# A change to a kernel

A Trainium2 kernel in Tile. Each change is traced through the code before it is run; then its result is given, and at the end why.

## The inputs

From the reference program:

~~~python
D_MODEL = 1024
BATCH = 1
SEQ = 256
DEPTH = 2
GRID_W = 64
PLE_DIM = 256
EPS = 1e-6
GLA_HEADS = 4
GLA_DK = 128
GLA_DV = 256
GLA_KEY = GLA_HEADS * GLA_DK
GLA_VAL = GLA_HEADS * GLA_DV
GLA_RANK = 16
GLA_TAU = 16.0
GLA_CHUNK = 64
ATTN_HEADS = 8
ATTN_KV_HEADS = 2
HEAD_DIM = 128
ATTN_Q = ATTN_HEADS * HEAD_DIM
ATTN_KV = ATTN_KV_HEADS * HEAD_DIM
Q_BLOCK = 128
ROPE_THETA = 10000.0
ROPE_AXIS_DIM = HEAD_DIM // 2
FFN_HIDDEN = -(-8 * D_MODEL // (3 * 256)) * 256
IN_SPLITS = (GLA_KEY, GLA_KEY, GLA_VAL, GLA_VAL, GLA_RANK, GLA_RANK,
             ATTN_Q, ATTN_KV, ATTN_KV, D_MODEL, D_MODEL)
IN_WIDTH = sum(IN_SPLITS)
kernel_name = "hybrid_gla_axialrope_gqa_encoder"
_drawn_inputs = setup_inputs
def setup_inputs(seed: int = 0) -> dict:
    key = jax.random.key(seed)
    ks = jax.random.split(key, 24)
    f32 = jnp.float32
    def w(k, shape, fan_in):
        return jax.random.normal(k, shape, f32) * (fan_in ** -0.5)
    def gain(k, shape):
        return 1.0 + 0.05 * jax.random.normal(k, shape, f32)
    return {
        "x": jax.random.normal(ks[0], (BATCH, SEQ, D_MODEL), f32),
        "p": jax.random.normal(ks[1], (DEPTH, BATCH, SEQ, PLE_DIM), f32),
        "g_mix_pre": gain(ks[2], (DEPTH, D_MODEL)),
        "w_in": w(ks[3], (DEPTH, D_MODEL, IN_WIDTH), D_MODEL),
        "w_alpha_up": w(ks[4], (DEPTH, 2, GLA_RANK, GLA_KEY), GLA_RANK),
        "b_alpha": 1.0 + 0.1 * jax.random.normal(ks[5], (DEPTH, 2, GLA_KEY), f32),
        "g_gla_out": gain(ks[6], (DEPTH, GLA_DV)),
        "g_q_norm": gain(ks[7], (DEPTH, HEAD_DIM)),
        "g_k_norm": gain(ks[8], (DEPTH, HEAD_DIM)),
        "w_o_gla": w(ks[9], (DEPTH, GLA_VAL, D_MODEL), GLA_VAL),
        "w_o_attn": w(ks[10], (DEPTH, ATTN_Q, D_MODEL), ATTN_Q),
        "w_out": w(ks[11], (DEPTH, D_MODEL, D_MODEL), D_MODEL),
        "g_mix_post": gain(ks[12], (DEPTH, D_MODEL)),
        "g_ffn_pre": gain(ks[13], (DEPTH, D_MODEL)),
        "w_ffn_in": w(ks[14], (DEPTH, D_MODEL, 2 * FFN_HIDDEN), D_MODEL),
        "w_ffn_out": w(ks[15], (DEPTH, FFN_HIDDEN, D_MODEL), FFN_HIDDEN),
        "g_ffn_post": gain(ks[16], (DEPTH, D_MODEL)),
        "w_ple_proj": w(ks[17], (DEPTH, PLE_DIM, D_MODEL), PLE_DIM),
        "w_ple_gate": w(ks[18], (DEPTH, D_MODEL, D_MODEL), D_MODEL),
        "g_ple_post": gain(ks[19], (DEPTH, D_MODEL)),
    }
def setup_inputs(seed=0):
    import zlib
    import numpy as np
    out = dict(_drawn_inputs(seed))
    spreads = {}
    factors = {'g_q_norm': 6.007, 'g_k_norm': 6.474}
    for name, (base, spread) in spreads.items():
        noise = np.random.default_rng([zlib.crc32(name.encode()), seed]).standard_normal(out[name].shape)
        drawn = base * np.exp(spread * noise) if base else spread * noise
        out[name] = __import__('jax').numpy.asarray(drawn.astype(out[name].dtype))
    for name, factor in factors.items():
        out[name] = (out[name] * factor).astype(out[name].dtype)
    return out
~~~

## The kernel

This version passes the check below. Parts that the changes do not touch are left out, as marked.

~~~python
import math
from contextlib import ExitStack, nullcontext
from itertools import chain
import concourse.bass as bass
import concourse.tile as tile
from concourse import mybir
from concourse._compat import with_exitstack
from concourse.masks import make_identity
F32 = mybir.dt.float32
F32R = mybir.dt.float32r
BF16 = mybir.dt.bfloat16
AF = mybir.ActivationFunctionType
ALU = mybir.AluOpType
AX = mybir.AxisListType
P = 128
T = 256
D = 1024
DEPTH = 2
EPS = 1e-6
SCRATCH = 1024
AHEAD, EMPTY, EMPTY_FIRST = 400, 100, 1600
WAIT, WAIT_FIRST, WAIT_NEXT, WAIT_H, WAIT_FFN, WAIT_MIX = 6, 4, 9, 5, 4, 3
W = dict(r=5, z=6, s0=4, s=3, s1=9, o0=1, o=1, k=4, q=3, a0=1, a1=4, a2=4, a3=1, g=6)
STEPS_FIRST = "00 10 01 11 02 12 03 13".split()
STEPS = "00 01 02 10 03 11 12 13".split()
HIDDEN = 2816
NBLK = HIDDEN // 256
FFN = "uu12u34u5u67" "uo12o34o5o67" "poo12o345o67"
PLAIN, PAIRS = (4, 5, 10), (2, 6, 8)
OUT = (0, 1, 2, 3, 4, 5, 10, 6, 7, 8, 9)
WAIT_PAIR, WAIT_LAST = 9, (3, 4)
UNIT = 2112
RQ = ((0, 288), (288, 672), (672, 1056))
C_GQ, C_GK, C_GV, C_GG, C_RA = 0, 512, 1024, 2048, 3072
C_AQ, C_AK, C_GA, C_GB = 3104, 4128, 4640, 5664
@with_exitstack
def trunk_kernel(ctx: ExitStack, tc: tile.TileContext, a: dict, out: bass.AP):
    nc = tc.nc
    PSUM = bass.MemoryType.PSUM
    cp = ctx.enter_context(tc.tile_pool(name="cp", bufs=1))
    rawp = ctx.enter_context(tc.tile_pool(name="rawp", bufs=2))
    wp = ctx.enter_context(tc.tile_pool(name="wp", bufs=4))
    bigp = ctx.enter_context(tc.tile_pool(name="bigp", bufs=9))
    b4p = ctx.enter_context(tc.tile_pool(name="b4p", bufs=10))
    smp = ctx.enter_context(tc.tile_pool(name="smp", bufs=4))
    accp = ctx.enter_context(tc.tile_pool(name="accp", bufs=8, space=PSUM))
    uid = [0]
    part = ["start"]
    def nm(s):
        uid[0] += 1
        return f"{s}_{part[0]}_{uid[0]}"
    def big(dt=F32):
        return bigp.tile([P, 2048], dt, tag="big", name=nm("big"))
    def mid(dt=F32):
        return b4p.tile([P, 1024], dt, tag="mid", name=nm("mid"))
    def acc():
        return accp.tile([P, 512], F32, tag="acc", name=nm("acc"))
    def aux():
        return accp.tile([P, 512], F32, tag="acc", name=nm("aux"))
    def t512():
        return smp.tile([P, 512], F32, tag="t512", name=nm("t512"), bufs=5)
    def small(n, tag, bufs=None):
        return smp.tile([P, n], F32, tag=tag, name=nm(tag), **({"bufs": bufs} if bufs else {}))
    def mm(o, lhsT, rhs, start, stop):
        return nc.tensor.matmul(o, lhsT, rhs, start=start, stop=stop)
    def mm3(o, l, r, start, stop):
        (lh, ll), (rh, rl) = l, r
        mm(o, lh, rh, start, False)
        mm(o, lh, rl, False, False)
        mm(o, ll, rh, False, stop)
    def vmul(out, in0, in1):
        nc.vector.tensor_tensor(out=out, in0=in0, in1=in1, op=ALU.mult)
    def vsub(out, in0, in1):
        nc.vector.tensor_tensor(out=out, in0=in0, in1=in1, op=ALU.subtract)
    def split(hi, lo, src):
        nc.scalar.copy(hi, src)
        vsub(lo, src, hi.bitcast(F32))
    h = cp.tile([P, 2, D], F32, tag="h", name="h")
    line = {}
    def on(e, f, *args, **kw):
        with tc.issue_after(line[e].ins) if e in line else nullcontext():
            line[e] = f(*args, **kw)
    grow = mid()[0:1, :]
    on("dma", nc.sync.dma_start, grow, a["g_mix_pre"][0].unsqueeze(0))
    def load_x(hf):
        for j in range(2):
            c = slice(j * 512, (j + 1) * 512)
            on("dma", nc.sync.dma_start, h[:, hf, c], a["x"][0, hf * P : (hf + 1) * P, c])
    ident = cp.tile([P, P], F32, tag="ident", name="ident")
    make_identity(nc, ident)
    neghalf = cp.tile([P, 8], F32, tag="neghalf", name="neghalf")
    nc.gpsimd.memset(neghalf, -0.5)
    def unit(w, kh, c0):
        return lambda t: [
            (
                t[:, :2048].rearrange("p (k c) -> p k c", c=512),
                w[kh * 512 : (kh + 1) * 512, c0 : c0 + 512].rearrange("(k p) c -> p k c", p=P),
            )
        ]
    def unit_gate_up(w, kh, b):
        return lambda t: [
            (
                t[:, :2048].rearrange("p (k c) -> p k c", c=512)[:, :, s * 256 : (s + 1) * 256],
                w[kh * 512 : (kh + 1) * 512, s * HIDDEN + b * 256 : s * HIDDEN + (b + 1) * 256].rearrange(
                    "(k p) c -> p k c", p=P
                ),
            )
            for s in range(2)
        ]
    def unit_rows(w, n, c0=0, c1=D, parts=1):
        if parts == 2:
            return lambda t: [
                (t[:, k * (c1 - c0) : (k + 1) * (c1 - c0)], w[(2 * n + k) * P : (2 * n + k + 1) * P, c0:c1])
                for k in range(2)
            ]
        return lambda t: [
            (
                t[:, : 2 * (c1 - c0)].rearrange("p (k c) -> p k c", k=2),
                w[n * 256 : (n + 1) * 256, c0:c1].rearrange("(k p) c -> p k c", p=P),
            )
        ]
    plan = []
    for l in range(DEPTH):
        w = a["w_in"][l]
        plan += [unit_rows(w, n, C_RA, C_RA + 1056, 2 if l + n == 0 else 1) for n in range(4)]
        for c0 in (C_AK, C_GQ, C_GK, C_GV, C_GV + 512, C_GG, C_GG + 512, C_GA, C_GA + 512, C_GB, C_GB + 512):
            plan += [unit(w, kh, c0) for kh in range(2)]
        for j in range(2):
            for wo in (a["w_o_gla"][l], a["w_o_attn"][l]):
# ... lines 130 to 137 left out
        for x in FFN.replace("p", ""):
            if x == "1":
                pair = pairs.pop(0)
            plan.append(plains.pop(0) if x == "u" else outs.pop(0) if x == "o" else (pair, int(x)))
        plan += outs
        plan += [unit_rows(a["w_ple_proj"][l], 0)]
        plan += [unit(a["w_ple_gate"][l], kh, j * 512) for kh in range(2) for j in range(2)]
    class Load:
        def __init__(self, make, own=None, waits=False):
            self.make, self.own, self.waits, self.raw, self.n = make, own, waits, None, 0
        def start(self):
            if self.own:
                self.raw = self.own()
            else:
                self.raw = rawp.tile([P, UNIT], F32, tag="raw", name=nm("raw"))
            return self.make(self.raw)
    class Stream:
        def __init__(self, depth):
# ... lines 156 to 158 left out
            for item in plan:
                if callable(item):
                    x = Load(item)
                    self.loads.append(x)
                    self.jobs.append(lambda x=x: self.plain(x))
                else:
                    units, n = item
                    if n == 1:
                        b11, b12, b21, b22 = units
                        x, z = (Load(b, lambda tag=tag: self.lent(tag), tag == "wh") for b, tag in ((b11, "wh"), (b12, "wl")))
                        y, q = Load(b22, big), Load(b21)
                        pairs[id(units)] = x, y, z, q
                        self.loads += [x, y, z]
                    if n == 5:
                        self.loads.append(q)
                    self.jobs.append(lambda p=pairs[id(units)], n=n: self.step(n, *p))
        def lent(self, tag):
            if tag == "wh":
                self.held += 1
                self.lend = False
            return wp.tile([P, UNIT], F32R, tag=tag, name=nm("lent")).bitcast(F32)
        def load(self, between=lambda: None):
            self.room += 1
            self.start(between)
        def start(self, between=lambda: None):
            while self.loads and (self.lend or not self.loads[0].waits) and (self.loads[0].own or self.room):
                x = self.loads.pop(0)
                self.room -= not x.own
                moves = x.start()
                for dst, src in moves:
                    if self.open:
                        nc.sync.dma_start(dst, src)
                    else:
                        on("dma", nc.sync.dma_start, dst, src)
                    between()
                x.n = sum(math.prod(dst.shape[1:]) for dst, _ in moves)
        def put(self, x, parts=2):
            wh = wp.tile([P, UNIT], F32R, tag="wh", name=nm("wh"))
            wl = wp.tile([P, UNIT], F32R, tag="wl", name=nm("wl"))
            self.ready.append((wh, wl))
            self.held += 1
            cuts = [slice(j * x.n // parts, (j + 1) * x.n // parts) for j in range(parts)]
            return [(wh[:, c], wl[:, c], x.raw[:, c]) for c in cuts]
        def pieces(self):
            return self.jobs.pop(0)()
        def plain(self, x):
            return self.put(x)
        def made(self, x):
            for piece in self.put(x):
                split(*piece)
        def step(self, n, x, y, z, q):
            c = slice(0, 2048)
            if n == 1:
                self.made(x)
                nc.vector.tensor_tensor(out=x.raw[:, c], in0=x.raw[:, c], in1=z.raw[:, c], op=ALU.add)
            elif n == 2:
                self.made(y)
                nc.vector.tensor_tensor(out=z.raw[:, c], in0=z.raw[:, c], in1=y.raw[:, c], op=ALU.add)
            elif n == 3:
                self.made(x)
                nc.vector.tensor_tensor(out=x.raw[:, c], in0=x.raw[:, c], in1=y.raw[:, c], op=ALU.add)
            elif n == 4:
                self.made(z)
            elif n == 5:
                self.made(x)
                nc.vector.tensor_tensor(out=x.raw[:, c], in0=x.raw[:, c], in1=q.raw[:, c], op=ALU.add)
            elif n == 6:
                self.made(q)
            else:
                self.load()
                self.made(x)
                self.held -= 1
                self.lend = True
        def fill(self):
            while self.open and self.held < self.depth and self.jobs:
                pieces = self.jobs.pop(0)()
                for piece in pieces or ():
                    split(*piece)
                if pieces:
                    self.load()
        def take(self):
            self.fill()
            return self.ready.pop(0)
        def done(self, n=1):
            self.held -= n
            self.start()
            self.fill()
    ws = Stream(4)
    def gain(v, t, n):
        nc.sync.dma_start(t[:, :n], v.unsqueeze(0).broadcast_to([P, n]))
        return t[:, :n]
    class Task:
        def __init__(self, gen, name, group=None):
            self.gen, self.name, self.left, self.over, self.group = gen, name, 0, False, group
            tasks.append(self)
            self.go()
        def go(self):
            kept, part[0] = part[0], self.name
            self.left = next(self.gen, None)
            part[0] = kept
            if self.left is None:
                self.over = True
                tasks.remove(self)
        def need(self):
            while not self.over:
                self.go()
    tasks = []
    def tick():
        for t in list(tasks):
            t.left -= 1
            if t.left <= 0:
                t.go()
    class Split:
        def __init__(self):
            self.t = {}
            self.makers = {0: [], 1: []}
        def at(self, k, n, t0, tn):
            if k // 4 not in self.t:
                self.t[k // 4] = big(F32R).rearrange("p (k s t) -> p k s t", s=2, t=T)
            t = self.t[k // 4]
            return [t[:, k % 4 : k % 4 + n, s, t0 : t0 + tn] for s in range(2)]
        def need(self, hf, k=None):
            kept = []
            for t in self.makers[hf]:
                if k is None or t.group in (None, k // 4):
                    t.need()
                else:
                    kept.append(t)
            self.makers[hf] = kept
        def put(self, src, k, n, t0, tn):
            split(*self.at(k, n, t0, tn), src.rearrange("p (k t) -> p k t", t=tn))
        def tok(self, k, hf):
            return [t[:, 0, :] for t in self.at(k, 1, hf * P, P)]
        def all(self, k):
            return [t[:, 0, :] for t in self.at(k, 1, 0, T)]
    def transpose_in(sp, src, k, n, hf, plain=None):
        ps = aux()
        for i in range(n):
            nc.tensor.transpose(ps[:, i * P : (i + 1) * P], src[:, i * P : (i + 1) * P], ident)
        with tc.high_priority(AHEAD):
            sp.put(ps[:, : n * P], k, n, hf * P, P)
        if plain is not None:
            nc.scalar.copy(plain, ps[:, : n * P])
    last_pow = [None]
    def in_turn():
        return tc.issue_after(last_pow[0].ins) if last_pow[0] is not None else nullcontext()
    def inv_sqrt(t, n, mul, add):
        with in_turn():
            nc.gpsimd.tensor_scalar(out=t, in0=t, scalar1=mul, scalar2=add, op0=ALU.mult, op1=ALU.add)
        last_pow[0] = nc.gpsimd.tensor_tensor(out=t, in0=t, in1=neghalf[:, :n], op=ALU.pow)
    last_square = [None]
    def row_rstd(parts, behind=None):
        ss, junk = small(3, "ss"), t512()
        for j, src in enumerate(parts):
            n = src.shape[-1]
            if j == 2 and behind is not None:
                last_square[0] = nc.vector.scalar_tensor_tensor(
                    out=junk[:, :n], in0=src, scalar=1.0 / 1024.0, in1=src, op0=ALU.mult, op1=ALU.mult,
                    accum_out=ss[:, j : j + 1],
                )
            else:
                with tc.issue_after(behind.ins) if j and behind is not None else nullcontext():
                    last_square[0] = nc.scalar.activation(
                        junk[:, :n], src, AF.Square, scale=1.0 / 32.0, accum_out=ss[:, j : j + 1]
                    )
        r = small(1, "rstd")
        with in_turn():
            if len(parts) == 3:
                nc.gpsimd.tensor_tensor(out=ss[:, 0:1], in0=ss[:, 0:1], in1=ss[:, 1:2], op=ALU.add)
            nc.gpsimd.tensor_scalar(
                out=r, in0=ss[:, 0:1], scalar1=ss[:, len(parts) - 1 : len(parts)], scalar2=EPS,
                op0=ALU.add, op1=ALU.add,
            )
        last_pow[0] = nc.gpsimd.tensor_tensor(out=r, in0=r, in1=neghalf[:, 0:1], op=ALU.pow)
        return r
    def scale_gain(out, in0, r, g):
        nc.vector.scalar_tensor_tensor(out=out, in0=in0, scalar=r, in1=g, op0=ALU.mult, op1=ALU.mult)
    def halves(t):
        return [t[:, j * 512 : (j + 1) * 512] for j in range(2)]
    def turn_in(sp, x, hf, wait, plain=None):
        def turn():
            yield wait
            for j, y in enumerate(halves(x)):
                transpose_in(sp, y, 4 * j, 4, hf, plain and plain[j])
        sp.makers[hf].append(Task(turn(), part[0]))
    def pre_norm(g, hf, sp, wait=WAIT, plain=None):
        x, gs = halves(h[:, hf, :]), halves(g)
        with tc.high_priority(AHEAD):
            xn = mid()
            r = row_rstd(x)
            for j, y in enumerate(halves(xn)):
                scale_gain(y, x[j], r, gs[j])
        turn_in(sp, xn, hf, wait, plain)
    def post_norm_add(parts, g, hf, behind=None, store=None):
        with tc.high_priority(AHEAD):
            yt = mid()
            r = row_rstd(parts, behind)
            cuts, c = [], 0
            for src in parts:
                cuts.append(slice(c, c + src.shape[-1]))
                c += src.shape[-1]
            for j, (src, c) in enumerate(zip(parts, cuts)):
                with tc.issue_after(last_square[0].ins) if j and len(parts) == 3 and behind is not None else nullcontext():
                    vmul(yt[:, c], src, g[:, c])
            for c in cuts if store else (slice(0, 512), slice(512, 1024)):
                x = h[:, hf, c]
                nc.vector.scalar_tensor_tensor(out=x, in0=yt[:, c], scalar=r, in1=x, op0=ALU.mult, op1=ALU.add)
                if store:
                    store(c)
    def amode(o, sp, hf, k0, w, first, last, c0=0):
        wh, wl = (t[:, :2048].rearrange("p (k c) -> p k c", c=512)[:, :, c0 : c0 + o.shape[-1]] for t in w)
        sp.need(hf, k0)
        for k in range(4):
            mm3(o, sp.tok(k0 + k, hf), (wh[:, k, :], wl[:, k, :]), first and k == 0, last and k == 3)
            if k % 2 and (k == 3 or o.shape[-1] == 512):
                tick()
    def wmode(os_, sp, k0, w, first, last):
        wh, wl = (t[:, :2048].rearrange("p (k c) -> p k c", c=512) for t in w)
        for hf in range(2):
            sp.need(hf, k0)
        for f in range(4):
            o = os_[f // 2][:, (f % 2) * T : (f % 2 + 1) * T]
            s = slice(f * P, (f + 1) * P)
            for k in range(4):
                mm3(
                    o, (wh[:, k, s], wl[:, k, s]), sp.all(k0 + k),
                    first and k == 0 and f % 2 == 0, last and k == 3 and f % 2 == 1,
                )
            tick()
    def times(o, act, first=True):
        wh, wl = (t[:, :2048].rearrange("p (k c) -> p k c", c=512) for t in ws.take())
        for k in range(4):
            (ah, al), h, lo = act(k), wh[:, k, :], wl[:, k, :]
            for n, (x, y) in enumerate(((ah, h), (ah, lo), (al, h))):
                nc.tensor.matmul(
                    o, x, y, start=first and k + n == 0, stop=k == 3 and n == 2, skip_group_check=not first
                )
            if k % 2:
                tick()
        ws.done()
    def sums(x):
        made = []
        def make():
# ... lines 402 to 409 left out
            for s in (a12, a22, a21, s2):
                parts = halves(mid(F32R))
                split(*parts, s)
                made.append([p.rearrange("p (k t) -> p k t", t=P) for p in parts])
                yield 1
        return made, Task(make(), part[0])
    def seven(sp, forms, gated):
        made, task = forms
        quad = lambda hf, j: lambda k: sp.tok(4 * j + k, hf)
        form = lambda i: lambda k: [p[:, k, :] for p in made[i]]
        def add(out, x, y):
            nc.vector.tensor_tensor(out=out, in0=x, in1=y, op=ALU.add)
        (p1, v), (p3, p7) = (halves(mid()) for _ in range(2))
        c11 = acc()
        times(c11, quad(0, 0))
        nc.scalar.copy(p1, c11)
        yield
        task.need()
        o = acc()
        times(o, form(0))
        nc.scalar.copy(p3, o)
        yield
        p5 = acc()
        times(p5, form(1))
        yield
        o = acc()
        times(o, form(2))
        nc.scalar.copy(p7, o)
        yield
        o = acc()
        times(o, form(3))
        vsub(v, o, p1)
# ... lines 442 to 453 left out
    def project_t(sp):
        o = [acc(), acc()]
        for kh in range(2):
            wmode(o, sp, kh * 4, ws.take(), kh == 0, kh == 1)
            ws.done()
        return o
    def project(sp):
        o = [acc(), acc()]
        for kh in range(2):
            w = ws.take()
            for hf in range(2):
                amode(o[hf], sp, hf, kh * 4, w, kh == 0, kh == 1)
            ws.done()
        return o
    def by_half(sp, then):
        us = {}
        for hf in range(2):
            o = [acc(), acc()]
            if hf == 1:
                o = [o[0], o[1][:, 0:256], acc()[:, 0:256]]
            for kh in range(2):
                for j in range(2):
                    if hf == 0:
                        us[kh, j] = ws.take()
                for j, t in enumerate(o):
                    amode(t, sp, hf, kh * 4, us[kh, min(j, 1)], kh == 0, kh == 1, 256 * (j == 2))
                    if hf == 1 and j != 1:
                        ws.done()
            then(hf, o)
    def rope_tables(l):
        ropes = []
        tab = mid()
        cosT, sinT = (tab[:, i * 256 : (i + 1) * 256].rearrange("p (s d) -> p s d", d=P) for i in range(2))
        nc.sync.dma_start(cosT, a["rope_cos"].rearrange("(s p) d -> p s d", p=P))
        nc.sync.dma_start(sinT, a["rope_sin"].rearrange("(s p) d -> p s d", p=P))
        for i, gname in enumerate(("g_q_norm", "g_k_norm")):
            gn = gain(a[gname][l], tab[:, 512 + i * P : 512 + (i + 1) * P], P)
            rt = small(512, f"rope{i}", 1)
            ct, sn = (t.rearrange("p (s d) -> p s d", d=P) for t in (rt[:, 0:256], rt[:, 256:512]))
            nc.gpsimd.tensor_tensor(out=ct, in0=cosT, in1=gn.unsqueeze(1).broadcast_to([P, 2, P]), op=ALU.mult)
            quad = lambda t: t.rearrange("p (x y i) -> p x y i", x=2, y=2)
            for y in range(2):
                for hf in range(2):
                    nc.gpsimd.tensor_tensor(
                        out=quad(sn[:, hf, :])[:, :, y, :],
                        in0=quad(sinT[:, hf, :])[:, :, y, :],
                        in1=quad(gn)[:, :, 1 - y, :],
                        op=ALU.mult,
                    )
            ropes.append((ct, sn))
        return ropes
    def up_weights(l):
        up = mid()[0:81, :].rearrange("p (d c) -> p d c", d=2)
        wup = mid(F32R)[0:81, :].rearrange("p (d c) -> p d c", d=2)
        nc.gpsimd.memset(up, 0.0)
        for r in (0, 32, 64):
            nc.sync.dma_start(up[r : r + 16], a["w_alpha_up"][l].rearrange("d r c -> r d c"))
            nc.sync.dma_start(up[r + 16 : r + 17], a["b_alpha"][l].unsqueeze(0))
        nc.scalar.copy(wup, up)
        vsub(wup[64:81], up[64:81], wup[64:81].bitcast(F32))
        return wup
    ones = mid()[0:1, 0:P]
    nc.gpsimd.memset(ones, 1.0)
    load_x(0)
    x1 = [lambda: load_x(1)]
    ws.load(lambda: x1 and x1.pop()())
    ws.load()
    unit_a, unit_b = ws.pieces()
    warm, gps = accp.tile([P, 512], F32, tag="acc", name="warm"), [aux(), aux()]
    def warm_up(n):
        for _ in range(n):
            on("pe", nc.tensor.transpose, warm[:, 0:P], ident, ident)
    warm_up(6)
    for dst, src in zip(gps, halves(grow)):
        on("pe", mm, dst, ones, src, True, True)
    warm_up(3)
    uT = Split()
    ss, rs, xn = [small(2, "ss") for _ in range(2)], [small(1, "rstd") for _ in range(2)], [mid(), mid()]
    hv = lambda hf, j: h[:, hf, j * 512 : (j + 1) * 512]
    def square(hf, j):
        on("act", nc.scalar.activation, t512(), hv(hf, j), AF.Square, scale=1.0 / 32.0, accum_out=ss[hf][:, j : j + 1])
    def rstd(hf):
        on("pool", nc.gpsimd.tensor_scalar,
           out=rs[hf], in0=ss[hf][:, 0:1], scalar1=ss[hf][:, 1:2], scalar2=EPS, op0=ALU.add, op1=ALU.add)
        on("pool", nc.gpsimd.tensor_tensor, out=rs[hf], in0=rs[hf], in1=neghalf[:, 0:1], op=ALU.pow)
        last_pow[0] = line["pool"]
    def normed(hf, k, n):
        c, cg = slice(k * P, (k + n) * P), slice(k % 4 * P, (k % 4 + n) * P)
        on("dve", nc.vector.scalar_tensor_tensor, out=xn[hf][:, c], in0=h[:, hf, c], scalar=rs[hf],
           in1=gps[k // 4][:, cg], op0=ALU.mult, op1=ALU.mult)
    def split_here(hi, lo, src):
        on("act", nc.scalar.copy, hi, src)
        on("dve", nc.vector.tensor_tensor, out=lo, in0=src, in1=hi.bitcast(F32), op=ALU.subtract)
    def turned(hf, k, n):
        ps = aux()
        for i in range(n):
            on("pe", nc.tensor.transpose, ps[:, i * P : (i + 1) * P], xn[hf][:, (k + i) * P : (k + i + 1) * P], ident)
        split_here(*uT.at(k, n, hf * P, P), ps[:, : n * P].rearrange("p (k t) -> p k t", t=P))
    def start():
        square(0, 0)
        square(0, 1)
        rstd(0)
        normed(0, 0, 2)
        split_here(*unit_a)
        square(1, 0)
        turned(0, 0, 2)
        normed(0, 2, 2)
        warm_up(4)
        square(1, 1)
        rstd(1)
        split_here(*unit_b)
        ws.load()
        normed(1, 0, 4)
        unit_c, unit_d = ws.pieces()
        yield 3
        turned(1, 0, 2)
        split_here(*unit_c)
        turned(0, 2, 2)
        split_here(*unit_d)
        turned(1, 2, 2)
        ws.load()
        for hf in range(2):
            normed(hf, 4, 4)
        yield 2
        for piece in ws.pieces():
            split_here(*piece)
        ws.load()
        ws.open = True
        ws.fill()
        yield WAIT_FIRST
        for hf in range(2):
            turned(hf, 4, 4)
    Task(start(), part[0])
    keep = cp.tile([P, 512], BF16, tag="keep", name="keep")
    nc.gpsimd.memset(keep, 1.0)
    nc.gpsimd.memset(keep.rearrange("p (c t) -> p c t", t=P)[:, :, 0:1], 0.0)
    raT = cp.tile([81, 2, T], F32R, tag="raT", name="raT")
    last_act, wup_next = None, None
    for l in range(DEPTH):
        part[0] = f"{l}rq"
        after_start = tc.issue_after(line["dma"].ins) if l == 0 else nullcontext()
        if l == 0:
            with after_start:
                ropes = rope_tables(0)
            wup = up_weights(0)
        if last_act is not None:
            with tc.issue_after(last_act.ins):
                lntab = nc.scalar.preload_act_table_set("natural_log_exp_and_others")
        else:
            lntab = nc.scalar.preload_act_table_set("natural_log_exp_and_others")
        def rope(src, n, tabs, hf, dst):
            ct, sn = tabs
            t2 = t512()
            hv = lambda t: t[:, : n * P].rearrange("p (h d) -> p h d", d=P)
            vmul(hv(dst), hv(src), ct[:, hf, :].unsqueeze(1).broadcast_to([P, n, P]))
            quad = lambda t: t.rearrange("p h (x y i) -> p h x y i", x=2, y=2)
            vmul(
                quad(hv(t2)),
                quad(hv(src))[:, :, :, ::-1, :],
                quad(sn[:, hf, :].unsqueeze(1)).broadcast_to([P, n, 2, 2, 32]),
            )
            nc.vector.tensor_tensor(out=hv(dst), in0=hv(dst), in1=hv(t2), op=ALU.add)
        def head_ss(src, n, junk, ss):
            for i in range(n):
                s = slice(i * P, (i + 1) * P)
                nc.scalar.activation(junk[:, s], src[:, s], AF.Square, accum_out=ss[:, i : i + 1])
        def put_ranks(o, hf):
            r = t512()[:, 0:192].rearrange("p (d r) -> p d r", d=2)
            nc.gpsimd.memset(r, 0.0)
            for c in (16, 80):
                nc.gpsimd.memset(r[:, :, c : c + 1], 1.0)
            src = o[:, 0:32].rearrange("p (d r) -> p d r", d=2)
            with tc.high_priority(EMPTY):
                nc.vector.tensor_copy(r[:, :, 0:16].bitcast(F32R), src)
                vsub(r[:, :, 32:48].bitcast(F32R), src, r[:, :, 0:16])
                nc.vector.tensor_copy(r[:, :, 64:80], r[:, :, 0:16])
            yield W["r"]
            ps = aux()
            for d in range(2):
                nc.tensor.transpose(ps[0:81, d * P : (d + 1) * P], r[:, d, 0:81], ident)
            nc.vector.tensor_copy(
                raT[:, :, hf * P : (hf + 1) * P], ps[0:81, 0 : 2 * P].rearrange("p (d t) -> p d t", d=2)
            )
        qrs, qss, ranks = [], [], []
        us = []
        for hf in range(2):
            qrs.append(mid())
            qss.append(small(8, "qss", 2))
        def put_q(hf, b, o):
            qr, ss = qrs[hf], qss[hf]
            with tc.high_priority(EMPTY if l else EMPTY_FIRST):
                if b == 0:
                    ranks.append(Task(put_ranks(o, hf), part[0]))
                c0, c1 = RQ[b]
                lo = 32 if b == 0 else 0
                n, hd = (c1 - c0 - lo) // P, max(c0 - 32, 0) // P
                src, dst = o[:, lo : c1 - c0], qr[:, hd * P : (hd + n) * P]
                head_ss(src, n, dst, ss[:, hd : hd + n])
                inv_sqrt(ss[:, hd : hd + n], n, 1.0, P * EPS)
                rope(src, n, ropes[0], hf, dst)
        def rq_step(o, hf, b, u):
            c0, c1 = RQ[b]
            uT.need(hf)
            for k in range(2):
                s = slice(k * 1056 + c0, k * 1056 + c1)
                mm3(
                    o[:, : c1 - c0], uT.tok(2 * u + k, hf), [t[:, s] for t in us[u]],
                    u == 0 and k == 0, u == 3 and k == 1,
                )
            tick()
        steps = [(int(x[0]), b, int(x[1])) for x in (STEPS if l else STEPS_FIRST) for b in range(3)]
        o = {}
        for n, (hf, b, u) in enumerate(steps):
            if u == len(us):
                us.append(ws.take())
            if (hf, b) not in o:
                o[hf, b] = acc()
            rq_step(o[hf, b], hf, b, u)
            if all(s[2] != u for s in steps[n + 1 :]):
# ... lines 673 to 678 left out
        def keys(o):
            krs = []
            for hf in range(2):
                with tc.high_priority(EMPTY):
# ... lines 683 to 686 left out
                    rope(o[hf], 2, ropes[1], hf, kr)
                    s = slice(hf * 256, (hf + 1) * 256)
                    split(avh[:, s], avl[:, s], o[hf][:, 256:512])
                    for i in range(2):
                        s = slice(i * P, (i + 1) * P)
                        nc.vector.tensor_scalar(
                            out=kr[:, s], in0=kr[:, s], scalar1=ss[:, i : i + 1], scalar2=None, op0=ALU.mult
                        )
                krs.append(kr)
            for hf in range(2):
                yield W["k"]
                ps = aux()
                for i in range(2):
                    s = slice(i * P, (i + 1) * P)
                    nc.tensor.transpose(ps[:, s], krs[hf][:, s], ident)
                kv = lambda t: t.rearrange("p (g t) -> p g t", t=T)[:, :, hf * P : (hf + 1) * P]
                split(kv(kTh), kv(kTl), ps[:, 0:256].rearrange("p (g t) -> p g t", t=P))
        keys = Task(keys(project(uT)), f"{l}kv")
        aT = Split()
        last_exp = [None]
        def softmax(g, hf, q):
            qh, ql, sc = q
            pr_ = mid().rearrange("p (h k) -> p h k", k=T)
            for b in range(2):
                s_ps = aux()
                for i in range(2):
                    hs = slice((2 * b + i) * P, (2 * b + i + 1) * P)
                    gs = slice(g * T, (g + 1) * T)
                    mm3(s_ps[:, i * T : (i + 1) * T], (qh[:, hs], ql[:, hs]), (kTh[:, gs], kTl[:, gs]), True, True)
                mx = small(2, "mx")
                nc.vector.tensor_reduce(
                    out=mx, in_=s_ps.rearrange("p (h k) -> p h k", k=T), axis=AX.X, op=ALU.max
                )
                nc.vector.scalar_tensor_tensor(
                    out=mx, in0=mx, scalar=-1.0, in1=sc[:, 2 * b : 2 * b + 2], op0=ALU.mult, op1=ALU.mult
                )
                sm = small(2, "sm")
                for i in range(2):
# ... lines 725 to 728 left out
                    )
                nc.vector.reciprocal(sm, sm)
                for i in range(2):
                    hd = 2 * b + i
                    nc.vector.tensor_scalar(
                        out=pr_[:, hd, :], in0=pr_[:, hd, :], scalar1=sm[:, i : i + 1], scalar2=None, op0=ALU.mult
                    )
            return pr_
        def turn_p(pr_):
            res = []
            for s in range(2):
                ps = aux()
                for i in range(4):
                    nc.tensor.transpose(ps[:, i * P : (i + 1) * P], pr_[:, i, s * P : (s + 1) * P], ident)
                pT = halves(mid(F32R))
                split(pT[0], pT[1], ps)
                res.append(pT)
            return res
        def attend(g):
            qs = []
            for hf in range(2):
                yield W["q"]
                ps = aux()
                for i in range(4):
                    hd = 4 * g + i
                    nc.tensor.transpose(ps[:, i * P : (i + 1) * P], qrs[hf][:, hd * P : (hd + 1) * P], ident)
                qh, ql = halves(mid(F32R))
                split(qh, ql, ps)
                qs.append((qh, ql, qss[hf][:, 4 * g : 4 * g + 4]))
            keys.need()
# ... lines 759 to 763 left out
            for hf in range(2):
                pT = turn_p(prs[hf])
                yield W["a2"]
                o = aux()
                for s in range(2):
                    vs = slice(s * 256 + g * P, s * 256 + (g + 1) * P)
                    mm3(o, (avh[:, vs], avl[:, vs]), pT[s], s == 0, s == 1)
                aT.put(o, 4 * g, 4, hf * P, P)
                yield W["a3"]
        def attention():
            for g_ in range(2):
                part[0] = f"{l}at{g_}"
                yield from attend(g_)
        attention = Task(attention(), f"{l}at")
        for hf in range(2):
            aT.makers[hf].append(attention)
        part[0] = f"{l}gqk"
        ws.depth = 3
        qk = big().rearrange("p (x h t) -> p x h t", x=2, t=T)
        for x in range(2):
            o = project_t(uT)
            for i in range(2):
                dst = qk[:, x, 2 * i : 2 * i + 2, :]
                src = o[i].rearrange("p (h t) -> p h t", t=T)
                if x == 0:
                    nc.scalar.activation(dst, src, AF.Copy, bias=0.0, scale=P**-0.5)
                else:
                    nc.scalar.copy(dst, src)
        part[0] = f"{l}gla"
        sc = []
        c128 = lambda t: t.rearrange("p (c t) -> p c t", t=P)
        ops = {}
        def decays(pr):
            for d in range(2):
                z = aux()
                for i in range(2):
                    hd = slice((2 * pr + i) * P, (2 * pr + i + 1) * P)
                    mm(z[:, i * T : (i + 1) * T], wup[:, d, hd], raT[:, d, :], True, True)
                (t0, t1), t2 = halves(mid()), t512()
                with tc.issue_after(lntab.ins):
                    nc.scalar.activation(t0, z, AF.Abs)
                nc.scalar.activation(t0, t0, AF.Exp, scale=-1.0)
                nc.scalar.activation(t0, t0, AF.Ln, bias=1.0)
                nc.vector.scalar_tensor_tensor(
                    out=t1, in0=z, scalar=0.0, in1=t0, op0=ALU.min, op1=ALU.subtract
                )
                step = 1 if d == 0 else -1
                nc.vector.tensor_tensor_scan(
                    out=t0[:, ::step], data0=keep, data1=t1[:, ::step], initial=0.0, op0=ALU.mult, op1=ALU.add
                )
                mid_, end = (63, 127) if d == 0 else (64, 0)
                own, far = (0, 1) if d == 0 else (1, 0)
                vsub(c128(t1), c128(t0), c128(t0)[:, :, mid_ : mid_ + 1].broadcast_to([P, 4, P]))
                nc.scalar.activation(t2, t1, AF.Exp, scale=1.0 / 16.0)
                eq, ek = small(2, "eq"), small(2, "ek")
                nc.scalar.activation(eq, c128(t0)[:, far::2, mid_], AF.Exp, scale=1.0 / 16.0)
                nc.scalar.activation(ek, c128(t1)[:, own::2, end], AF.Exp, scale=1.0 / 16.0)
                nc.scalar.activation(t0, t1, AF.Exp, scale=-1.0 / 16.0)
                hp = slice(2 * pr, 2 * pr + 2)
                flat = lambda t: t.rearrange("p h t -> p (h t)")
                vmul(t2, flat(qk[:, 0, hp, :]), t2)
                vmul(t0, flat(qk[:, 1, hp, :]), t0)
                qf, kf = c128(t1[:, 0:256]), c128(t1[:, 256:512])
                vmul(qf, c128(t2)[:, far::2, :], eq.unsqueeze(2).broadcast_to([P, 2, P]))
                vmul(kf, c128(t0)[:, own::2, :], ek.unsqueeze(2).broadcast_to([P, 2, P]))
                ops[pr, d] = (c128(t2), c128(t0), qf, kf)
# ... lines 830 to 854 left out
        on = big().rearrange("p (s c) -> p s c", s=2)
# ... lines 856 to 895 left out
        v.extend(
            wp.tile([P, UNIT], F32R, tag=tag, name=nm("v"))[:, :2048].rearrange("p (s c) -> p s c", s=2)
# ... lines 898 to 910 left out
        def out_gate():
            while not (gla.over and attention.over):
                yield 1
            for hf in range(2):
                sg = mid()
                with tc.issue_after(last_exp[0].ins):
                    nc.scalar.activation(sg, gg[:, hf, :], AF.Sigmoid)
                for j, t in enumerate(halves(sg)):
                    s = slice(j * 512, (j + 1) * 512)
                    vmul(t, t, gg[:, hf, s])
                    vmul(t, t, on[:, hf, s])
                turn_in(gT, sg, hf, W["g"])
# ... lines 923 to 935 left out
        for j in range(2):
            for br, src in enumerate((gT, aT)):
                for hf, o in enumerate(project(src)):
                    sl = [s[:, hf, j * 512 : (j + 1) * 512] for s in sgate]
                    vmul(sl[br], o, sl[br])
                    if br == 1:
                        nc.vector.tensor_tensor(out=sl[0], in0=sl[0], in1=sl[1], op=ALU.add)
                        def turn(src=sl[0], j=j, hf=hf):
                            yield WAIT_MIX
                            transpose_in(mixT, src, 4 * j, 4, hf)
# ... lines 946 to 953 left out
        def after_out(hf, o):
            post_norm_add(o, gpost, hf)
            pre_norm(gpre, hf, u2, plain=plain[hf])
# ... lines 957 to 959 left out
        us = [[ws.take() for _ in range(2)] for _ in range(2)]
        def turned(src, k, n, hf, wait=WAIT_FFN):
            def turn():
                yield wait
                transpose_in(hid, src, k, n, hf)
            hid.makers[hf].append(Task(turn(), part[0], k // 4))
        for hf in range(2):
# ... lines 967 to 979 left out
        def block(b):
            sg = t512()
            o = [acc(), acc()]
            for kh in range(2):
# ... lines 984 to 987 left out
                if kh == 1:
                    for hf in range(2):
                        c = slice(hf * 256, (hf + 1) * 256)
                        nc.scalar.activation(sg[:, c], o[hf][:, 0:256], AF.Silu)
                        vmul(sg[:, c], o[hf][:, 256:512], sg[:, c])
                    def turn():
                        yield WAIT_FFN
                        ps = aux()
                        for k in range(2):
                            for hf in range(2):
                                nc.tensor.transpose(
                                    ps[:, k * T + hf * P : k * T + (hf + 1) * P],
                                    sg[:, hf * 256 + k * P : hf * 256 + (k + 1) * P], ident,
                                )
                        with tc.high_priority(AHEAD):
                            hid.put(ps, 2 * b, 2, 0, T)
# ... lines 1004 to 1007 left out
        def pair(b):
            def gated(hf, gate, up):
                sg = t512()
                nc.scalar.activation(sg, gate, AF.Silu)
                vmul(sg, up, sg)
                turned(sg, 2 * b, 4, hf, WAIT_LAST[hf] if b == PAIRS[-1] else WAIT_PAIR)
            return seven(u2, forms, gated)
# ... lines 1015 to 1028 left out
        def turn_p_in():
            yield 16
            ps = aux()
            for k in range(2):
                for hf in range(2):
                    nc.tensor.transpose(
                        ps[:, k * T + hf * P : k * T + (hf + 1) * P], pin[:, hf, k * P : (k + 1) * P], ident
                    )
            split(pT[0], pT[1], ps.rearrange("p (k t) -> p k t", t=T))
# ... lines 1038 to 1056 left out
        ws.lend = False
# ... lines 1058 to 1063 left out
        for hf in range(2):
# ... lines 1065 to 1074 left out
        for hf in range(2):
# ... lines 1076 to 1108 left out
        uT = nxt
        wup = wup_next
_INS = [
# ... lines 1112 to 1115 left out
def _rope_tables():
    import numpy as np
    t = np.arange(T)
    inv = (np.float32(10000.0) ** (-np.arange(0, 64, 2, dtype=np.float32) / np.float32(64))).astype(np.float32)
    pos = np.stack([t // 64, t % 64], axis=1).astype(np.float32)
    ang = (pos[:, :, None] * inv[None, None, :]).astype(np.float32)
    c, s = np.cos(ang), np.sin(ang)
    cos = np.stack([c, c], axis=2).reshape(T, P).astype(np.float32)
    sin = np.stack([-s, s], axis=2).reshape(T, P).astype(np.float32)
    return cos, sin
def kernel(**inputs):
# ... lines 1127 to 1135 left out
    for name, arr in named:
        arr = _np.ascontiguousarray(arr)
        arrays[f"in_{name}_dram"] = arr
        aps[name] = nc.dram_tensor(
            f"in_{name}_dram", arr.shape, _mybir.dt.from_np(arr.dtype), kind="ExternalInput"
        ).ap()
    out = nc.dram_tensor("out_0_dram", (1, T, D), _mybir.dt.float32, kind="ExternalOutput").ap()
# ... lines 1143 to 1147 left out
~~~

## The check

Each version is built for the chip and then run in the instruction-level simulator with its race detector on. The run must end, and the outputs must be finite and agree with the reference within bounds. A version can fail by a data race, a semaphore race, a deadlock, NaN or inf, wrong values, a read of memory that it has not written, or a refusal by the build. The simulator fills memory that was never written with NaN and refuses most reads of bytes that still belong to an earlier tile. Tile gives a tile its slot at its first write; tiles of one tag take their slots in the order in which the code first writes them, while other ready work may be reordered; a deadlock over slots is found when the kernel is built. The race detector takes semaphore waits and drains, with what follows from them, as order. Queue order serves between TensorE's matmuls and transposes, except in the row-tile case below; on another engine it does not order a compute instruction's write after an earlier compute instruction's read, whatever the distance. It also counts as data races, when nothing orders them, two engines on one PSUM bank and 32-partition quadrant, reads included; two matmuls from different row tiles of one tiling mode into one bank and quadrant; and two Pool instructions in which different Q7 cores both read or both write the same 16 partitions, the cores being counted from each operand's start partition. A wait on an engine's compute instruction covers its earlier compute instructions. Most reads of SBUF or PSUM bytes last written under another tensor's name are refused, padding included.

## Change 1, to the kernel above

~~~diff
--- before.py
+++ after.py
@@ -80,8 +80,12 @@
     def on(e, f, *args, **kw):
         with tc.issue_after(line[e].ins) if e in line else nullcontext():
             line[e] = f(*args, **kw)
-    grow = mid()[0:1, :]
-    on("dma", nc.sync.dma_start, grow, a["g_mix_pre"][0].unsqueeze(0))
+    keep = cp.tile([P, 512], BF16, tag="keep", name="keep")
+    on("dve", nc.vector.memset, keep, 1.0)
+    on("dve", nc.vector.memset, keep.rearrange("p (c t) -> p c t", t=P)[:, :, 0:1], 0.0)
+    gmix = mid()
+    def load_gain(c0, c1):
+        on("dma", nc.sync.dma_start, gmix[:, c0:c1], a["g_mix_pre"][0, c0:c1].unsqueeze(0).broadcast_to([P, c1 - c0]))
     def load_x(hf):
         for j in range(2):
             c = slice(j * 512, (j + 1) * 512)
@@ -512,21 +516,18 @@
         nc.scalar.copy(wup, up)
         vsub(wup[64:81], up[64:81], wup[64:81].bitcast(F32))
         return wup
-    ones = mid()[0:1, 0:P]
-    nc.gpsimd.memset(ones, 1.0)
     load_x(0)
-    x1 = [lambda: load_x(1)]
-    ws.load(lambda: x1 and x1.pop()())
+    load_gain(0, 256)
+    load_x(1)
     ws.load()
-    unit_a, unit_b = ws.pieces()
-    warm, gps = accp.tile([P, 512], F32, tag="acc", name="warm"), [aux(), aux()]
+    load_gain(256, 1024)
+    ws.load()
+    (ah, al, a_raw), (bh, bl, b_raw) = ws.pieces()
+    warm = accp.tile([P, 512], F32, tag="acc", name="warm")
     def warm_up(n):
         for _ in range(n):
-            on("pe", nc.tensor.transpose, warm[:, 0:P], ident, ident)
-    warm_up(6)
-    for dst, src in zip(gps, halves(grow)):
-        on("pe", mm, dst, ones, src, True, True)
-    warm_up(3)
+            on("pe", mm, warm, keep[:, 0:P], keep, True, True)
+    warm_up(13)
     uT = Split()
     ss, rs, xn = [small(2, "ss") for _ in range(2)], [small(1, "rstd") for _ in range(2)], [mid(), mid()]
     hv = lambda hf, j: h[:, hf, j * 512 : (j + 1) * 512]
@@ -538,39 +539,45 @@
         on("pool", nc.gpsimd.tensor_tensor, out=rs[hf], in0=rs[hf], in1=neghalf[:, 0:1], op=ALU.pow)
         last_pow[0] = line["pool"]
     def normed(hf, k, n):
-        c, cg = slice(k * P, (k + n) * P), slice(k % 4 * P, (k % 4 + n) * P)
+        c = slice(k * P, (k + n) * P)
         on("dve", nc.vector.scalar_tensor_tensor, out=xn[hf][:, c], in0=h[:, hf, c], scalar=rs[hf],
-           in1=gps[k // 4][:, cg], op0=ALU.mult, op1=ALU.mult)
+           in1=gmix[:, c], op0=ALU.mult, op1=ALU.mult)
     def split_here(hi, lo, src):
         on("act", nc.scalar.copy, hi, src)
         on("dve", nc.vector.tensor_tensor, out=lo, in0=src, in1=hi.bitcast(F32), op=ALU.subtract)
-    def turned(hf, k, n):
+    def turn(hf, k, n):
         ps = aux()
         for i in range(n):
             on("pe", nc.tensor.transpose, ps[:, i * P : (i + 1) * P], xn[hf][:, (k + i) * P : (k + i + 1) * P], ident)
-        split_here(*uT.at(k, n, hf * P, P), ps[:, : n * P].rearrange("p (k t) -> p k t", t=P))
+        return *uT.at(k, n, hf * P, P), ps[:, : n * P].rearrange("p (k t) -> p k t", t=P)
+    def turned(hf, k, n):
+        split_here(*turn(hf, k, n))
     def start():
-        square(0, 0)
-        square(0, 1)
+        first, rest = slice(0, 288), slice(288, 1056)
+        for hf in range(2):
+            for j in range(2):
+                square(hf, j)
         rstd(0)
         normed(0, 0, 2)
-        split_here(*unit_a)
-        square(1, 0)
         turned(0, 0, 2)
+        warm_up(4)
+        split_here(ah[:, first], al[:, first], a_raw[:, first])
+        rstd(1)
+        normed(1, 0, 2)
+        split_here(ah[:, rest], al[:, rest], a_raw[:, rest])
+        yield 1
+        turned(1, 0, 2)
+        split_here(bh[:, first], bl[:, first], b_raw[:, first])
+        split_here(bh[:, rest], bl[:, rest], b_raw[:, rest])
+        ws.load()
+        unit_c, unit_d = ws.pieces()
         normed(0, 2, 2)
-        warm_up(4)
-        square(1, 1)
-        rstd(1)
-        split_here(*unit_b)
-        ws.load()
-        normed(1, 0, 4)
-        unit_c, unit_d = ws.pieces()
+        normed(1, 2, 2)
         yield 3
-        turned(1, 0, 2)
+        turned(0, 2, 2)
         split_here(*unit_c)
-        turned(0, 2, 2)
+        turned(1, 2, 2)
         split_here(*unit_d)
-        turned(1, 2, 2)
         ws.load()
         for hf in range(2):
             normed(hf, 4, 4)
@@ -584,9 +591,6 @@
         for hf in range(2):
             turned(hf, 4, 4)
     Task(start(), part[0])
-    keep = cp.tile([P, 512], BF16, tag="keep", name="keep")
-    nc.gpsimd.memset(keep, 1.0)
-    nc.gpsimd.memset(keep.rearrange("p (c t) -> p c t", t=P)[:, :, 0:1], 0.0)
     raT = cp.tile([81, 2, T], F32R, tag="raT", name="raT")
     last_act, wup_next = None, None
     for l in range(DEPTH):
~~~

### Trace

1. Inventory, in diff order.
   - Hunk 1: `grow` goes. `keep` (cp, BF16, [128,512]) is now built first by two DVE memsets on the `dve` line. `gmix = mid()` and `load_gain` bring g_mix_pre in by broadcast DMA.
   - Hunk 2: `ones`, the interleaved x load and the two `gps` banks go. Loads run x half 0, gain 0:256, x half 1, unit 0, gain 256:1024, unit 1. Warm-up becomes bf16 matmuls of N=512 into `warm`, 13 of them.
   - Hunk 3: `normed` reads `gmix`. `turned` is cut into `turn` and `split_here`. `start()` is reordered: unit 0 is split in four column pieces, and a `yield 1` is added.
   - Hunk 4: the old Pool memsets of `keep` are removed.

2. `keep` is written by `on("dve", nc.vector.memset, keep, 1.0)`, then column 0 of each 128-block is zeroed. Its first reader is now `on("pe", mm, warm, keep[:, 0:P], keep, True, True)`, later in the code under the same tile. The operands are both BF16, lhsT [128,128] and rhs [128,512]; the output is 512 fp32 = 2048 bytes. The Trainium skill's PSUM page caps one matmul at one 2 KiB bank, so this fits exactly. The later reader, `data0=keep` in `decays`, sees the same values as before.

3. PSUM slots: tag `acc` has 8. Before the change `warm` and two `gps` tiles were live; now only `warm` is, until `warm_up(4)` inside `start()`. Pressure falls by two banks, and nothing reads `warm`.

4. `gmix`: could `normed` read columns not loaded? `normed(0, 0, 2)` reads 0:256, filled by `load_gain(0, 256)`. `normed(hf, 4, 4)` reads 512:1024, filled by `load_gain(256, 1024)`, emitted before `start()`. A broadcast source for a DMA is allowed, and the destination is SBUF [128, n]. The operand moves from PSUM to SBUF, with `h` and `gmix` both starting at partition 0: the same quadrant. This place is sound.

5. Loads: each `ws.load()` raises `room` by 1 and starts one unit. Unit 0 is `unit_rows(..., 2)`: two moves of 1056 columns, so `x.n` = 2112. `ws.pieces()` calls `put` with 2 parts, giving cuts 0:1056 (a) and 1056:2112 (b). The tuple unpacking matches, `ready` holds one entry and `held` is 1. The third raw tile needs the slot of unit 0's raw (bufs=2); its `ws.load()` is emitted after both b splits, so their dependencies precede it.

6. Names: `turn` and `turned` are rebound later in the layer loop at the same function level, and `start()` calls both late through closures. Does `start()` end before that? Its yields are 1, 3, 2 and 4, so it resumes at ticks 1, 4, 6 and 10. `rq_step` ticks once per step and there are 24 steps, so it ends after step index 9, long before the rebinding.

7. Does each step find its uT blocks emitted? `Task(start(), ...)` is not in `uT.makers`, so `uT.need(hf)` waits for nothing and only tick counts order the code. STEPS_FIRST gives indices 0-2 = (hf 0, u 0), 3-5 = (1, 0), 6-8 = (0, 1), 9-11 = (1, 1), 12-14 = (0, 2).
   - Index 0 reads blocks 0,1 of half 0: `turned(0, 0, 2)` ran before the first yield.
   - Index 3 reads half 1 blocks 0,1: emitted at tick 1, after index 0.
   - Index 6 reads blocks 2,3 of half 0: emitted at tick 4, after index 3.
   - Index 9 reads half 1 blocks 2,3: tick 4 too.
   - Index 12 reads block 4: emitted at tick 10, after index 9.
   All uT reads follow their writes.

8. Now the weights of unit 0 under the same count. What is written before the first yield? `split_here(ah[:, first], ...)` covers columns 0:288 and `ah[:, rest]` covers 288:1056. Then comes `yield 1`. The lines `split_here(bh[:, first], bl[:, first], b_raw[:, first])` and the `rest` one stand after it. The constructor runs `self.go()` once, so the generator stops there with `left` = 1.

9. Is there any tick between the constructor and index 0? The printed code there builds `raT`, then `rope_tables(0)`, `up_weights(0)`, the table preload, helper definitions and two `mid()`/`small` pairs; none calls `tick()`. Index 0 then does `us.append(ws.take())`. `take` calls `fill`, which does nothing because `ws.open` is still unset on this path, and pops unit 0's (wh, wl).

10. Index 0 is `rq_step(o, 0, 0, 0)` with c0=0, c1=288. For k=0, s = 0:288, which is written. For k=1, s = `slice(k * 1056 + c0, k * 1056 + c1)` = 1056:1344. Those are exactly the columns of `bh[:, first]` and `bl[:, first]`. `tick()` comes only after both values of k. So the three matmuls of k=1 read `wh[:, 1056:1344]` twice and `wl[:, 1056:1344]` once, before any write of those columns has been traced.

11. Could scheduling repair this? Dependencies follow code order through the tile's access history. The read has no earlier writer on those bytes, and the later ACT copy and DVE subtract become writes after a read, so they must wait for the matmuls. The order is fixed the wrong way round on every schedule. The tiles have slots, because the a pieces wrote them, so no allocation fault stops this earlier. They are the first `wh` and `wl` tiles of `wp`, hence the bytes were never written in the kernel.

12. Index 1 (b=1) runs after tick 1 and finds b split, as do the later steps. Unit 1 enters `ready` at tick 1, before index 6. In the removed order `split_here(*unit_b)` stood before the first yield; that is what protected index 0.

13. Deadlock check: the b copies wait on index 0's matmuls, which wait on a splits and `turned(0, 0, 2)`, already issued. The PE line places the transposes of `turned(1, 0, 2)` behind the warm-up and the transposes of `turned(0, 0, 2)`. No printed edge closes a cycle.

14. Weighing: the certain fault is index 0's read of columns 1056:1344 of unit 0's `wh` and `wl` before they are written. The bytes hold the simulator's NaN fill, so NaN would follow in the b=0 accumulator of half 0, but the unwritten read comes first. The forecast is a failure by a read of memory never written.

Verdict before the run: it reads memory that it has not written, or goes out of bounds (chance of passing: 3 in 100).

### Result

The version read memory that it had not written, or went out of bounds.

~~~text
RuntimeError: Attempt to read data for sbuf tensor wh_start_4_99 (id: 13) accessed memory that's uninitialized
~~~

## Trying a fix

Steps 8 to 10 found this fault. `wh_start_4_99` is unit 0's `wh`: `nm` numbers `gmix` 1, the two raws 2 and 3, then `wh` 4. A repair can trace the `bh[:, first]` split before `yield 1`; its `rest` is first read at index 1.

~~~diff
--- before.py
+++ after.py
@@ -566,7 +566,7 @@
         normed(1, 0, 2)
         split_here(ah[:, rest], al[:, rest], a_raw[:, rest])
+        split_here(bh[:, first], bl[:, first], b_raw[:, first])
         yield 1
         turned(1, 0, 2)
-        split_here(bh[:, first], bl[:, first], b_raw[:, first])
         split_here(bh[:, rest], bl[:, rest], b_raw[:, rest])
         ws.load()
~~~

Index 0 reads 0:288 and 1056:1344 of unit 0, now both written before the constructor returns. Index 1 reads up to 1728, written at tick 1 with the `rest` piece; index 3 finds half 1's blocks, index 6 unit 1. No tile is added, so slot counts stay. The moved copy and subtract wait only for unit 0's load and earlier line members, so no cycle appears. The remaining risk is a second fault in the reordered start or in left-out lines. Chance of passing: 87 in 100.

The patched version passed the check.

The pass confirms that index 0's reads now have a writer, and the other hunks pass with it, none tested alone; the patched version was not run on a chip. The patch cures the fault. It keeps the column pieces and `yield 1`, and gives up only the place of `turned(1, 0, 2)` ahead of the `bh[:, first]` split on the lines. Moving `yield 1` below both b splits is another place to mend; it was not run.

## Why change 1 failed

The deciding rule comes from the language and the code: dependencies follow trace order, so a split traced after the matmuls becomes a write after their read and can never feed them. Before the change, `split_here(*unit_b)` stood before the first yield, inside the constructor's single `go()`. A chip would be harmed by the code's own order: the matmuls would multiply stale SBUF bytes (not run).

The trace in hindsight. The forecast was right, and by the real cause. Step 10 decided it, with steps 8 and 9 showing that only the a pieces existed and that no tick came between; all three hold. Step 11 holds too: the tile had a slot from the a pieces, and the message says uninitialized, not another tile's data. The patched version shares the gain broadcast, the bf16 warm-up and the DVE memsets of `keep`, which bears out steps 2 to 4 for the simulator only. Steps 5 and 9 leaned on the starting values of `room` and `open` in `Stream`, which are not printed; the `wh` number 4 bears out one raw tile per `ws.load()`, and `ws.open = True` inside `start()` suggests that `open` was unset until then.

To carry over. When writes are moved across a yield in a tick-driven generator, list what is traced before the first yield and compare its columns with all that the first consumer reads before its first tick, every k included. A consumer of such a generator's data is protected by the tick count alone where no registered maker, `need()` or polled flag makes it wait.
